# A change to a kernel

A Trainium2 kernel in Tile. Each change is traced through the code before it is run; then its result is given, and at the end why.

## The inputs

From the reference program:

~~~python
D_MODEL = 1024
BATCH = 1
SEQ = 256
DEPTH = 2
CTX_LEN = 256
GRID_W = 64
HEAD_DIM = 64
MIX_W = D_MODEL
A_HEADS = D_MODEL // (4 * HEAD_DIM)
A_DK = HEAD_DIM // 2
A_DV = HEAD_DIM
A_W = A_HEADS * HEAD_DIM
B_HEADS = 3 * D_MODEL // (8 * HEAD_DIM)
B_KV_HEADS = 2
B_W = B_HEADS * HEAD_DIM
B_KV_W = B_KV_HEADS * HEAD_DIM
C_HEADS = 3 * D_MODEL // (8 * HEAD_DIM)
C_W = C_HEADS * HEAD_DIM
WIN_H = 8
WIN_W = 16
Q_BLOCK = 128
ROPE_THETA = 10000.0
EPS = 1e-6
SPLIT_SIZES = (A_W, A_W, A_W, A_W, B_W, B_KV_W, B_KV_W, B_W, C_W, C_W, C_W, C_W)
IN_W = sum(SPLIT_SIZES)
N_MIXERS = 2
RMS_EPS = 1e-6
LN_EPS = 1e-5
GMLP_EXPAND = 2
GMLP_WIDTH = GMLP_EXPAND * D_MODEL
GMLP_CHUNK = 128
GMLP_GROUPS = 8
GMLP_GROUP_WIDTH = GMLP_WIDTH // GMLP_GROUPS
HEADS_PER_GROUP = D_MODEL // HEAD_DIM
DILATED_GROUPS = ((128, 1), (512, 4), (2048, 16))
N_DIL_GROUPS = len(DILATED_GROUPS)
ATTN_WIDTH = HEADS_PER_GROUP * HEAD_DIM
ATTN_BLOCK = 128
N_A_LAYERS = (DEPTH + 1) // 2
def setup_inputs(seed=0):
    out = dict(first_inputs(seed))
    for name, value in second_inputs(seed + 1).items():
        if name != "x":
            out[name + "_2"] = value
    return out
def setup_inputs(seed=0):
    import zlib
    import numpy as np
    out = dict(_drawn_inputs(seed))
    spreads = {}
    factors = {'norm_g': 4.282,
     'b_ada': 4.317,
     'diff_q_norm': 8.0,
     'diff_k_norm': 8.0,
     'lambda_q1': 5.256,
     'lambda_k1': 7.892,
     'lambda_q2': 8.0,
     'lambda_k2': 8.0,
     'diff_subln': 6.096,
     'gqa_q_norm': 8.0,
     'gqa_k_norm': 8.0,
     'nat_q_norm': 8.0,
     'nat_k_norm': 8.0,
     'nat_rpb': 8.0,
     'a_ln_b_2': 30.265,
     'norm_post_2': 4.885,
     'a_ln_g_2': 8.0,
     'a_b_s_2': 4.253}
    for name, (base, spread) in spreads.items():
        noise = np.random.default_rng([zlib.crc32(name.encode()), seed]).standard_normal(out[name].shape)
        drawn = base * np.exp(spread * noise) if base else spread * noise
        out[name] = jnp.asarray(drawn.astype(out[name].dtype))
    for name, factor in factors.items():
        out[name] = (out[name] * factor).astype(out[name].dtype)
    return out
~~~

## The kernel

This version passes the check below. Parts that the changes do not touch are left out, as marked.

~~~python
import math
from contextlib import ExitStack
import numpy as np
import concourse.bass as bass
import concourse.tile as tile
from concourse import mybir
from concourse.masks import make_identity
from concourse._compat import with_exitstack
F32 = mybir.dt.float32
F32R = mybir.dt.float32r
F16 = mybir.dt.float16
BF16 = mybir.dt.bfloat16
AF = mybir.ActivationFunctionType
ALU = mybir.AluOpType
AX = mybir.AxisListType
PSUM = bass.MemoryType.PSUM
P = 128
D = 1024
KC = D // P
EPS = 1e-6
LN_EPS = 1e-5
NEG = -1.0e30
BANKS = {"pj": 3, "sc": 2, "tr": 2}
NW, NRAW, NEARLY = 8, 3, 12
PSCALE = 2.0**14
PLAIN = ("", "", "", "")
HALF = ("", "g", "", "g")
MOST = ("g", "g", "", "g")
KINDS = ("A", "A", "B", "B", "C", "C", "C")
YCOL = (0, 128, 256, 448, 640, 768, 896)
class Line:
    def __init__(self):
        self.t = 0.0
        self.tasks = []
        self.free = {}
    def add(self, gen, delay=0.0, after=()):
        task = {"gen": gen, "at": self.t + delay, "delay": delay, "after": list(after), "done": None}
        self.tasks.append(task)
        return task
    def spend(self, us):
        self.t += us
    def at(self, task):
        if any(d["done"] is None for d in task["after"]):
            return None
        return max([task["at"]] + [d["done"] + task["delay"] for d in task["after"]])
    def step(self, task):
        try:
            d = next(task["gen"])
            task["after"] = []
            task["at"] = self.t + d
        except StopIteration:
            task["done"] = self.t
            self.tasks.remove(task)
    def poll(self):
        while True:
            for task in self.tasks:
                at = self.at(task)
                if at is not None and at <= self.t:
                    break
            else:
                return
            self.step(task)
    def finish(self, *tasks):
        while [x for x in (tasks or self.tasks) if x["done"] is None]:
            at, _, task = min(
                (self.at(x), i, x) for i, x in enumerate(self.tasks) if self.at(x) is not None
            )
            self.t = max(self.t, at)
            self.step(task)
    def take(self, what, n, of):
        held = self.free.setdefault(what, [0.0] * of)
        held.sort()
        if held[n - 1] > self.t:
            return False
        held[:n] = [math.inf] * n
        return True
    def give(self, what, n, later=0.0):
        held = self.free[what]
        for _ in range(n):
            held[held.index(math.inf)] = self.t + later
@with_exitstack
def tile_kernel(ctx, tc, a, out):
    nc = tc.nc
    per = ctx.enter_context(tc.tile_pool(name="per", bufs=1))
    wpool = ctx.enter_context(tc.tile_pool(name="wpool", bufs=1))
    sm = ctx.enter_context(tc.tile_pool(name="sm", bufs=1))
    hpool = ctx.enter_context(tc.tile_pool(name="hpool", bufs=1))
    scr = ctx.enter_context(tc.tile_pool(name="scr", bufs=1))
    psum = ctx.enter_context(tc.tile_pool(name="psum", bufs=1, space=PSUM))
    ident = per.tile([P, P], F32, name="ident")
    make_identity(nc, ident)
    mhalf = per.tile([P, 8], F32, name="mhalf")
    nc.gpsimd.memset(mhalf, -0.5)
    xs = per.tile([P, 2, D], F32, name="xs")
    ccol = per.tile([P, KC, 2], F32, name="ccol")
    gcols = per.tile([P, 2, KC], F32, name="gcols")
    nc.sync.dma_start(ccol, a["ccol"])
    nc.sync.dma_start(gcols, a["gcols"])
    line = Line()
    def urgent(n):
        def deco(f):
            def g(*p, **k):
                with tc.high_priority(n):
                    return f(*p, **k)
            return g
        return deco
    stage = [wpool, NRAW]
    def load_raw(src, q):
        pool, n = stage
        raw = pool.tile([P, 2, 512], F32, tag="raw", bufs=n, name="raw")
        w = src.shape[2]
        nk = 1024 // w
        flat = raw.rearrange("p k c -> p (k c)").rearrange("p (k c) -> p k c", c=w)
        nc.sync.dma_start(flat, src[:, nk * q : nk * q + nk, :])
        return raw
    def load_piece(src, q, how=""):
        w = src.shape[2]
        nk = 1024 // w
        flat = lambda t: t.rearrange("p k c -> p (k c)").rearrange("p (k c) -> p k c", c=w)
        raw = load_raw(src, q)
        hi = wpool.tile([P, 2, 512], F32R, tag="whi", bufs=NW, name="whi")
        lo = wpool.tile([P, 2, 512], F32R, tag="wlo", bufs=NW, name="wlo")
# ... lines 123 to 132 left out
    def load_w(src, how=PLAIN):
        return [c for q in range(src.shape[2] // P) for c in load_piece(src, q, how[q])]
    def mm3(ps, act, tb, w, c0, c1, k0=0, first=True, last=True, ks=range(KC)):
# ... lines 136 to 147 left out
    def rstd_of(ss, n, scale, eps, tag):
        ms = sm.tile([P, 8], F32, tag=tag + "m", bufs=4, name="ms")
        nc.gpsimd.tensor_scalar(ms[:, :n], ss, scale, eps, ALU.mult, ALU.add)
        rs = sm.tile([P, 8], F32, tag=tag + "r", bufs=4, name="rs")
        nc.gpsimd.tensor_tensor(rs[:, :n], ms[:, :n], mhalf[:, :n], ALU.pow)
        return rs[:, :n]
    def s512(name):
        return scr.tile([P, 512], F32, tag="s512", bufs=3, name=name)
    def bank(tag, name, shape=(P, 512)):
        return psum.tile(list(shape), F32, tag=tag, bufs=BANKS[tag], name=name)
    po_bank = psum.tile([P, 2, 2, P], F32, name="po_bank")
    po_next = [0]
    def po_slot():
        po_next[0] ^= 1
        return po_bank[:, po_next[0]]
    def x_act():
        return tuple(hpool.tile([P, KC, 256], F32R, tag=f"hx{t}", name=f"hx{t}") for t in "hl")
    def row_rstd(x, vec=False):
        ss = sm.tile([P, 2], F32, tag="hss", bufs=4, name="hss")
        for hf in range(2):
            junk = scr.tile([P, 512], BF16, tag="sq", bufs=1, name="junk")
            xh = x[:, hf * 512 : (hf + 1) * 512]
            if vec:
                nc.vector.tensor_tensor_reduce(junk, xh, xh, 1.0, 0.0, ALU.mult, ALU.add, ss[:, hf : hf + 1])
            else:
                nc.scalar.activation(junk, xh, AF.Square, accum_out=ss[:, hf : hf + 1])
        sst = sm.tile([P, 1], F32, tag="hst", bufs=4, name="hst")
        nc.vector.tensor_tensor(sst, ss[:, 0:1], ss[:, 1:2], ALU.add)
        return rstd_of(sst, 1, 1.0 / D, EPS, "h")
# ... lines 177 to 180 left out
        ps = bank("tr", "hps", (P, 4, P))
# ... lines 182 to 209 left out
    def row_halves(t, src):
        nc.sync.dma_start(t, src.partition_broadcast(P))
        return [t[:, hf * 512 : (hf + 1) * 512] for hf in range(2)]
    def y_to_act(c, tb, act, scale):
        hi, lo = act
        n = len(c)
        ps = bank("tr", "yps", (P, 4, P))
        for i, (src, _) in enumerate(c):
            nc.tensor.transpose(ps[:, i, :], src, ident)
        c0 = c[0][1]
        t = slice(tb * P, (tb + 1) * P)
        nc.scalar.mul(hi[:, c0 : c0 + n, t], ps[:, :n, :], scale)
        nc.vector.scalar_tensor_tensor(
            lo[:, c0 : c0 + n, t], ps[:, :n, :], scale, hi[:, c0 : c0 + n, t].bitcast(F32), ALU.mult, ALU.subtract
        )
    def split_v(dst, src, wk, eng=nc.vector):
        w = src.shape[-1]
        of = lambda t: t.rearrange("p (n m d) -> p n m d", m=dst.shape[2], d=64)
        v1, v2, v3 = (dst[:, :, :, i, :] for i in range(3))
        nc.scalar.copy(v1, of(src))
        r1 = of(wk.tile([P, 256], F32, tag="vr", bufs=1, name="vr")[:, :w])
        eng.tensor_tensor(r1, of(src), v1, ALU.subtract)
        nc.gpsimd.tensor_copy(v2, r1)
        nc.gpsimd.tensor_tensor(v3, r1, v2, ALU.subtract)
    @urgent(400)
    def softmax_t(pss, n, nm, sign, z, wk):
        nch = n // P
        pe = wk.tile([P, n], F32, tag="pe", bufs=2, name="pe")
        zs = [z] + [small(1, "zp", 4) for _ in pss[1:]]
        c = 0
        for ps, zz in zip(pss, zs):
            w = ps.shape[-1]
            nc.scalar.activation(pe[:, c : c + w], ps, AF.Exp, bias=nm, scale=sign, accum_out=zz)
            c += w
        for zz in zs[1:]:
            nc.gpsimd.tensor_tensor(z, z, zz, ALU.add)
        pp = wk.tile([P, 2, n], F16, tag="pp", bufs=2, name="pp")
        nc.scalar.mul(pp[:, 0, :], pe, PSCALE)
        nc.vector.scalar_tensor_tensor(pp[:, 1, :], pe, PSCALE, pp[:, 0, :], ALU.mult, ALU.subtract)
        pt = wk.tile([P, 2, nch, P], F16, tag="pt", bufs=3, name="pt")
        nc.sync.dma_start_transpose(
            out=pt.rearrange("p a c q -> p (a c) q"), in_=pp.rearrange("p a n -> p (a n)")
        )
        return pt
    @urgent(40)
    def scores(units):
        for i in range(3):
            for o, q, k in units:
                nc.tensor.matmul(o, q[i == 2], k[i == 1], start=(i == 0), stop=(i == 2))
    @urgent(80)
    def pv(ps, pt, vs):
        n = len(vs)
        for i, v in enumerate(vs):
            v = v.rearrange("p t d -> p (t d)")
            nc.tensor.matmul(ps, pt[:, 0, i, :], v[:, 0:128], start=(i == 0), stop=False)
            nc.tensor.matmul(ps[:, 64:128], pt[:, 0, i, :], v[:, 128:192], start=False, stop=False)
            nc.tensor.matmul(ps, pt[:, 1, i, :], v[:, 0:128], start=False, stop=(i == n - 1))
    def small(w, tag, bufs=4):
        return sm.tile([P, w], F32, tag=tag, bufs=bufs, name=tag)
    def first_block():
        with ExitStack() as st:
            pool = lambda name, **k: st.enter_context(tc.tile_pool(name=name, **k))
# ... lines 272 to 274 left out
            x1d = dr.tile([2, P, D], F32, name="x1d")
            def act_tiles(strm):
                if strm == "x":
                    return x_act()
                return tuple(hp.tile([P, KC, 256], F32R, tag=f"h{strm}{t}", name=f"h{strm}{t}") for t in "hl")
            H = {"x": act_tiles("x"), "c": act_tiles("c")}
            yc = [hp.tile([P, D], F32, name=f"yc{tb}") for tb in range(2)]
            ytok = [xs[:, 0, :], xs[:, 1, :], yc[0], yc[1]]
            consts = {}
            bcol = tb_.tile([P, 2, 3, KC], F32, name="bcol")
            nc.sync.dma_start(bcol, a["bcol"])
            nc.gpsimd.tensor_scalar(bcol[:, :, 1, :], bcol[:, :, 1, :], 1.0, None, ALU.add)
            th = tb_.tile([P, KC, 2], F32, name="cth")
            nc.scalar.activation(th, ccol, AF.Tanh, scale=0.5)
            csil = tb_.tile([P, KC, 2], F32, name="csil")
            nc.vector.scalar_tensor_tensor(csil, th, 1.0, ccol, ALU.add, ALU.mult)
            nc.vector.tensor_scalar(csil, csil, 0.5, None, ALU.mult)
            cst = tb_.tile([P, KC, 32], F32, name="cst")
            nc.vector.memset(cst, 0.0)
            nc.vector.tensor_copy(cst[:, :, 0:2], csil)
            sel = tb_.tile([P, 2], F32, name="sel")
            nc.vector.tensor_reduce(
                sel, ident.rearrange("p (a b) -> p b a", a=4)[:, 0:2, :], AX.X, ALU.add
            )
            mcol = [tb_.tile([P, 3, 2, KC], F32, name=f"mcol{l}") for l in range(2)]
            def ada(l, s):
                ps = bank("sc" if l == 0 and s < 4 else "pj", "adaps")
                for q in range(4):
                    raw = load_raw(a["w_ada"][l, s], q)
                    for k in (2 * q, 2 * q + 1):
                        r = slice(32 * (k % 4), 32 * (k % 4) + 32)
                        nc.tensor.matmul(
                            ps[r, :], cst[:, k, :], raw[:, k % 2, :], start=(k < 4), stop=(k >= 4)
                        )
                rows = s512("rows")
                nc.scalar.copy(rows, ps)
                cps = bank("tr", "cps", (P, 4, 2))
                for j in range(4):
                    nc.tensor.matmul(cps[:, j, :], rows[:, j * P : (j + 1) * P], sel, start=True, stop=True)
                k = slice(4 * (s % 2), 4 * (s % 2) + 4)
                o = mcol[l][:, s // 2, :, k].rearrange("p i k -> p k i")
                nc.vector.tensor_tensor(
                    o, cps, bcol[:, l, s // 2, k].unsqueeze(2).to_broadcast([P, 4, 2]), ALU.add
                )
                if s // 2 == 1:
# ... lines 320 to 322 left out
            def h_halves(l, blks, rstds, hfs):
                for hf in hfs:
                    for blk in blks:
                        act, i = (H["x"], 0) if blk < 2 else (H["c"], 1)
                        make_h_half(
                            ytok[blk], rstds[blk], hf, slice((blk % 2) * P, (blk % 2) * P + P), act,
                            mcol[l][:, 1, i, :], mcol[l][:, 0, i, :],
                        )
# ... lines 331 to 345 left out
            def slab_state(l, s, kd):
                vw = 64 if kd == "B" else 128
                qk = [wk.tile([P, 4, 2, P], F32R, tag="qk" + t, bufs=2, name="qk") for t in "hl"]
                qx = None
                if kd == "B":
                    qx2 = wk.tile([P, 2, 4, P], F32R, tag="aux", bufs=1, name="qx")
                    qx = [qx2[:, i] for i in range(2)]
                vt = wk.tile([P, 4, vw // 64, 3, 64], BF16, tag="vt", bufs=2, name="vt")
                bias = None
                if kd == "C":
                    bias = wk.tile([P, 2, 2, 256], F32, tag="aux", bufs=1, name="rpb")
                    for hh in range(2):
                        for tb in range(2):
                            nc.sync.dma_start(bias[:, hh, tb, :], a["rpb"][l, 2 * (s - 4) + hh, tb])
                return qk, qx, vt, bias, {}
            def project(l, s, kd, S, blk, w, tabs, gtab, subt):
                qw = 192 if kd == "B" else 128
                vw = 64 if kd == "B" else 128
                gw = 192 if kd == "B" else 128
                d = 32 if kd == "A" else 64
                qk, qx, vt, bias, gates = S
                strm, tb = ("x", blk) if blk < 2 else ("c", blk - 2)
                full = strm == "x" or l == 0
                act = H[strm]
                ps = bank("pj", "pj")
                c0 = 0 if full else qw
                c1 = 512 if full else 256 + vw
                mm3(ps[:, : c1 - c0], act, tb, w, c0, c1)
                pj = wk.tile([P, 512], F32, tag="ev", bufs=4, name="ev")
# ... lines 375 to 377 left out
                sq = scr.tile([P, 256], F32, tag="sq", bufs=1, name="sq")
                nc.scalar.activation(sq[:, c0:256], ps[:, : 256 - c0], AF.Square)
                ss = small(8, "ss")
                nc.vector.tensor_reduce(
                    ss[:, :ng], sq[:, c0:256].rearrange("p (g d) -> p g d", d=d), AX.X, ALU.add
                )
                rs = rstd_of(ss[:, :ng], ng, 1.0 / d, EPS, "q")
                if full:
                    tg = wk.tile([P, 192], F32, tag="tg", bufs=1, name="tg")
                    nc.scalar.activation(tg[:, :gw], pj[:, cg : cg + gw], AF.Tanh, scale=0.5)
                    gt_ = wk.tile([P, 192], F32, tag=f"gate{blk}", bufs=2 if blk < 2 else 1, name="gate")
                    nc.vector.scalar_tensor_tensor(
                        gt_[:, :gw], tg[:, :gw], 1.0, pj[:, cg : cg + gw], ALU.add, ALU.mult
                    )
                    if kd == "A":
# ... lines 393 to 398 left out
                fin = wk.tile([P, 320], F32, tag="fin", bufs=2, name="fin")
                if strm == "x" and kd != "C":
                    t1 = wk.tile([P, 256], F32, tag="t1", bufs=1, name="t1")
                    t2 = wk.tile([P, 256], F32, tag="t2", bufs=1, name="t2")
# ... lines 403 to 407 left out
                    for i in range(2):
                        nc.vector.tensor_tensor(hv(fin, i), hv(t1, i), hv(t2, 1 - i), ALU.add)
                else:
                    times_tab(nc.vector, kd, fin, qn, gtab[kd], full)
                if kd == "B":
                    nc.gpsimd.tensor_copy(fin[:, 256:320], fin[:, 192:256])
                wins = (0, 192, 128) if kd == "B" else (0, 128)
                tp = bank("tr", "tp", (P, 4, P))
                b0 = 0 if full else 1
                for i, c in enumerate(wins):
                    if i == 1 or full:
                        nc.tensor.transpose(tp[:, i, :], fin[:, c : c + P], ident)
                parts = [(tp[:, b0:2, :], [t[:, blk, b0:2, :] for t in qk])]
                if kd == "B" and full:
                    parts.append((tp[:, 2, :], [t[:, blk, :] for t in qx]))
                for src, (hi, lo) in parts:
                    nc.scalar.copy(hi, src)
                    nc.vector.tensor_tensor(lo, src, hi.bitcast(F32), ALU.subtract)
            def attend(l, s, kd, S, blk, lam):
                d = 32 if kd == "A" else 64
                qk, qx, vt, bias, gates = S
                strm, tb = ("x", blk) if blk < 2 else ("c", blk - 2)
                kb0 = 0 if strm == "x" else 2
                nk = (4 - kb0) * P
                yt = ytok[blk]
                gate = gates[blk]
                if kd == "A":
                    prs = [[(64 * hh + 32 * m, qk, hh) for m in range(2)] for hh in range(2)]
                elif kd == "B":
                    prs = [[(0, qk, 0), (64, qk, 0)], [(0, qx, 0)]]
                else:
                    prs = [[(0, qk, 0), (64, qk, 1)]]
                for ip, pr in enumerate(prs):
                    n = len(pr)
                    us, scs = [], []
                    for r0, qt, vh in pr:
                        sc_ = bank("sc", "sc")
                        r = slice(r0, r0 + d)
                        us.append((
                            sc_[:, :nk],
                            [t[r, blk, 0, :] if qt is qk else t[r, blk, :] for t in qt],
                            [t[r, kb0:4, 1, :] for t in qk],
                        ))
                        scs.append(sc_)
                    scores(us)
                    po = po_slot()
                    z = small(2, "z", 6)
                    for i, (r0, qt, vh) in enumerate(pr):
                        ps = scs[i][:, :nk]
                        nm = small(1, "nm")
                        if kd == "C" and strm == "x":
                            m1, m2 = small(1, "m1"), small(1, "m2")
                            nc.vector.tensor_reduce(m1, ps[:, 256:], AX.X, ALU.max)
                            nc.vector.tensor_tensor_reduce(
                                ps[:, :256], ps[:, :256], bias[:, i, tb, :], 1.0, m1, ALU.add, ALU.max, m2
                            )
                            nc.vector.tensor_scalar(nm, m2, -1.0, None, ALU.mult)
                        else:
                            nc.vector.tensor_reduce(nm, ps, AX.X, ALU.max, negate=True)
                        pt = softmax_t([ps], nk, nm, 1.0, z[:, i : i + 1], wk)
                        pv(po[:, i, :], pt, [vt[:, kb, vh] for kb in range(kb0, 4)])
                    rz = small(2, "rz", 6)
                    nc.vector.reciprocal(rz[:, :n], z[:, :n])
                    ov = wk.tile([P, 2, 64], F32, tag="ov", bufs=2, name="ov")
                    nc.vector.tensor_reduce(
                        ov[:, :n, :], po[:, :n, :].rearrange("p m (t d) -> p m d t", t=2), AX.X, ALU.add
                    )
                    if kd == "A":
                        lr = small(1, "lr")
                        nc.gpsimd.tensor_tensor(lr, rz[:, 1:2], lam, ALU.mult)
                        nc.vector.tensor_scalar(ov[:, 1, :], ov[:, 1, :], lr, None, ALU.mult)
                        od = wk.tile([P, 64], F32, tag="od", bufs=2, name="od")
# ... lines 480 to 482 left out
                        oq = wk.tile([P, 64], F32, tag="oq", bufs=1, name="oq")
                        so = small(1, "so")
                        nc.scalar.activation(oq, od, AF.Square, scale=1.0 / PSCALE, accum_out=so)
                        ro = rstd_of(so, 1, 1.0 / 64, EPS, "o")
                        c = slice(64 * ip, 64 * ip + 64)
                        nc.vector.scalar_tensor_tensor(
                            yt[:, YCOL[s] + 64 * ip : YCOL[s] + 64 * ip + 64], od, ro, gate[:, c],
# ... lines 490 to 498 left out
            def h_all(l, blk):
                rs = {blk: row_rstd(ytok[blk])}
                h_halves(l, (blk,), rs, (0, 1))
            def y_out(ya, blk, cs_):
                yt = ytok[blk]
                y_to_act(
                    [(yt[:, c * P : (c + 1) * P], c) for c in cs_], blk % 2,
                    ya["x" if blk < 2 else "c"], 0.5 / PSCALE,
                )
            gd = [dr.tile([2, KC, P], F32, name=f"gd{l}") for l in range(2)]
            def gates_out(l):
                ps = bank("tr", "gps")
                nc.tensor.transpose(ps[0:16, 0:P], mcol[l][:, 2, :, :].rearrange("p i k -> p (i k)"), ident)
                g = s512("grow")[0:16, 0:P]
                nc.scalar.copy(g, ps[0:16, 0:P])
                nc.sync.dma_start(gd[l].rearrange("i k p -> (i k) p"), g)
            def gates_of(l, i):
                return row_halves(
                    scr.tile([P, D], F32, tag="rowb", bufs=1, name="gtb"), gd[l][i].rearrange("k p -> (k p)")
                )
            def residual(l, blk):
                if l == 0:
                    load_x((blk,))
                else:
                    nc.sync.dma_start(ytok[blk], x1d[blk])
            def out_proj(l, blk, ya, ws, gt):
                strm, tb = ("x", blk) if blk < 2 else ("c", blk - 2)
                for n in range(2):
                    c = slice(n * 512, (n + 1) * 512)
                    ps = bank("pj", "ops")
                    mm3(ps, ya[strm], tb, ws[n], 0, 512)
                    o = ytok[blk][:, c]
                    nc.vector.tensor_tensor(ps, ps, gt[n], ALU.mult)
                    nc.vector.tensor_tensor(o, o, ps, ALU.add)
                    if l == 0 and strm == "x":
                        nc.sync.dma_start(x1d[tb, :, c], o)
            def load_x(blks):
                for blk in blks:
                    src = a["x" if blk < 2 else "ctx"]
                    nc.sync.dma_start(ytok[blk], src[(blk % 2) * P : (blk % 2) * P + P, :])
            with tc.tile_pool(name="stage", bufs=1) as early:
# ... lines 540 to 555 left out
            for nm, w in (("cosA", 32), ("sinA", 32), ("cosB", 64), ("sinB", 64)):
                t = tb_.tile([P, 2, w], F32, name=nm)
                nc.sync.dma_start(t, a[nm])
                consts[nm] = t
            for l in range(2):
                gains = tb_.tile([P, 448], F32, tag="gains", name="gains")
# ... lines 562 to 565 left out
                lp = tb_.tile([P, 2, 32], F32, tag="lp", name="lp")
                nc.vector.tensor_tensor(lp, lamv[:, 0:2, :], lamv[:, 2:4, :], ALU.mult)
                ld = tb_.tile([P, 2], F32, tag="ld", name="ld")
                nc.vector.tensor_reduce(ld, lp, AX.X, ALU.add)
                le = tb_.tile([P, 2], F32, tag="le", name="le")
                nc.scalar.activation(le, ld, AF.Exp)
                lam = tb_.tile([P, 1], F32, tag="lam", name="lam")
                nc.vector.tensor_tensor(lam, le[:, 0:1], le[:, 1:2], ALU.subtract)
                nc.vector.tensor_scalar(lam, lam, float(np.float32(lam_init)), None, ALU.add)
                for c0, c1, f in ((0, 32, 32.0**-0.5), (64, 128, 0.125), (192, 256, 0.125), (320, 448, 1.0 - lam_init)):
                    nc.vector.tensor_scalar(gains[:, c0:c1], gains[:, c0:c1], f, None, ALU.mult)
# ... lines 577 to 582 left out
                for kd, n, dd in (("A", 2, 32), ("B", 2, 64)):
                    for cn in ("cos", "sin"):
                        t = tb_.tile([P, 2, n, dd], F32, tag=cn + kd + "t", name=cn + kd + "t")
# ... lines 586 to 594 left out
                for s in range(7):
                    kd = KINDS[s]
                    w = w0 if l == 0 and s == 0 else load_w(a["w_in"][l, s], PLAIN if l else MOST)
                    S = slab_state(l, s, kd)
# ... lines 599 to 663 left out
    def post_add(tb, parts, npost, dst=None):
        ssp = small(4, "pss", 2)
        ts = []
        for i, (ps, c) in enumerate(parts):
            w = ps.shape[-1]
            junk = scr.tile([P, 512], BF16, tag="sq", bufs=1, name="junk")
            nc.scalar.activation(junk[:, :w], ps, AF.Square, accum_out=ssp[:, i : i + 1])
            ts.append(s512("otmp")[:, :w])
            nc.vector.tensor_tensor(ts[i], ps, npost[:, c], ALU.mult)
            if i:
                nc.vector.tensor_tensor(ssp[:, 0:1], ssp[:, 0:1], ssp[:, i : i + 1], ALU.add)
        rs = rstd_of(ssp[:, 0:1], 1, 1.0 / D, EPS, "p")
        for t, (_, c) in zip(ts, parts):
            nc.vector.scalar_tensor_tensor(xs[:, tb, c], t, rs, xs[:, tb, c], ALU.mult, ALU.add)
            if dst is not None:
                nc.sync.dma_start(dst[tb * P : (tb + 1) * P, c], xs[:, tb, c])
    def row(t, src):
        nc.sync.dma_start(t, src.partition_broadcast(P))
        return t
    def gmlp(hx):
        with ExitStack() as st:
            pool = lambda name, **k: st.enter_context(tc.tile_pool(name=name, **k))
            wk = pool("gwk", bufs=1)
            gp = pool("gp", bufs=1)
            lng = gp.tile([P, 2048], F32, name="lng")
            nc.sync.dma_start(lng, a["ln_g"][0].partition_broadcast(P))
            lnb = gp.tile([P, 2048], F32, name="lnb")
            nc.sync.dma_start(lnb, a["ln_b"][0].partition_broadcast(P))
            bs = gp.tile([P, 8], F32, name="bs")
            nc.sync.dma_start(bs, a["b_s"])
            ws = gp.tile([P, 8, P], F32, name="ws")
# ... lines 695 to 700 left out
            vn = [gp.tile([P, 2048], F32, name=f"vn{tb}") for tb in range(2)]
            st6 = [gp.tile([P, 4, 6], F32, name=f"st6_{tb}") for tb in range(2)]
            vws = {}
            for s, tb in ((0, 0), (1, 0), (0, 1), (1, 1), (2, 0), (2, 1), (3, 0), (3, 1)):
                    if tb == 0:
                        vws[s] = load_w(a["a_w_in"][s], HALF if s < 2 else PLAIN)
                    w = vws[s]
                    pj = bank("pj", "pj")
                    mm3(pj, hx, tb, w, 0, 512)
                    c = slice(s * 512, (s + 1) * 512)
                    nc.scalar.activation(vn[tb][:, c], pj, AF.Gelu)
                    nc.vector.bn_stats(st6[tb][:, s, :], vn[tb][:, c])
            for tb in range(2):
                mv = sm.tile([P, 2], F32, tag="mv", bufs=2, name="mv")
                nc.vector.bn_aggr(mv, st6[tb])
                rs = rstd_of(mv[:, 1:2], 1, 1.0, LN_EPS, "l")
                for s in range(4):
                    c = slice(s * 512, (s + 1) * 512)
                    nc.vector.tensor_scalar(vn[tb][:, c], vn[tb][:, c], mv[:, 0:1], rs, ALU.subtract, ALU.mult)
                    nc.vector.tensor_tensor(vn[tb][:, c], vn[tb][:, c], lng[:, c], ALU.mult)
                    nc.vector.tensor_tensor(vn[tb][:, c], vn[tb][:, c], lnb[:, c], ALU.add)
            ya = tuple(gp.tile([P, 16, 256], F32R, name=t) for t in ("yh", "yl"))
            for g in range(8):
                w = load_w(a["a_w_in"][4 + g])
                for tb in range(2):
                    pj = bank("pj", "pj")
                    mm3(pj, hx, tb, w, 0, 512)
                    sv = bank("sc", "sv", (P, 256))
                    nc.tensor.matmul(
                        sv, ws[:, g, :], vn[tb][:, g * 256 : (g + 1) * 256], start=True, stop=True
                    )
                    gu = wk.tile([P, 256], F32, tag="gu", bufs=2, name="gu")
                    nc.scalar.activation(gu, pj[:, 0:256], AF.Gelu)
                    tz = wk.tile([P, 256], F32, tag="tz", bufs=2, name="tz")
                    nc.scalar.activation(tz, pj[:, 256:512], AF.Tanh, scale=0.5)
                    nc.vector.scalar_tensor_tensor(gu, sv, bs[:, g : g + 1], gu, ALU.add, ALU.mult)
                    nc.vector.scalar_tensor_tensor(tz, tz, 1.0, pj[:, 256:512], ALU.add, ALU.mult)
                    y = wk.tile([P, 256], F32, tag="gy", bufs=2, name="gy")
                    nc.vector.tensor_tensor(y, gu, tz, ALU.mult)
                    y_to_act([(y[:, i * P : (i + 1) * P], 2 * g + i) for i in range(2)], tb, ya, 0.5)
            npost = row(gp.tile([P, D], F32, name="npost"), a["npost"][0])
            pss = [[bank("sc", "ops")] for tb in range(2)]
            wo = lambda n, kh: load_w(a["a_w_out"][2 * n + kh])
            for kh in range(2):
# ... lines 745 to 748 left out
            for tb in range(2):
                pss[tb].append(bank("pj", "ops"))
                for kh in range(2):
                    mm3(pss[tb][1], ya, tb, w1[kh], 0, 512, k0=8 * kh, first=(kh == 0), last=(kh == 1))
                post_add(tb, [(pss[tb][n], slice(512 * n, 512 * n + 512)) for n in range(2)], npost)
                if tb == 0:
                    h2 = x_act()
                    npre = row_halves(gp.tile([P, D], F32, name="npre"), a["npre"][1])
                make_h_gain(tb, h2, npre)
            return h2
    def dilated(hx):
        with ExitStack() as st:
            pool = lambda name, **k: st.enter_context(tc.tile_pool(name=name, **k))
            wk = pool("dwk", bufs=1)
            dp = pool("dp", bufs=1)
            mask = dp.tile([P, 1152], F32, name="mask")
            nc.sync.dma_start(mask, a["dmask"])
            rope = {}
            for nm in ("cosD", "sinD"):
                rope[nm] = dp.tile([P, 2, 64], F32, name=nm)
                nc.sync.dma_start(rope[nm], a[nm])
            ya = tuple(dp.tile([P, KC, 256], F32R, name=t) for t in ("yh", "yl"))
            def proj(w, tb, n=512):
                pj = bank("pj", "pj")[:, :n]
                mm3(pj, hx, tb, w, 0, n)
                return pj
            def rotate(pj, w, tb):
                t2 = wk.tile([P, 512], F32, tag="t2", bufs=1, name="t2")[:, :w]
                fin = wk.tile([P, 512], F32, tag="fin", bufs=2, name="fin")[:, :w]
                v3 = lambda t: t.rearrange("p (g d) -> p g d", d=64)
                hv = lambda t, j: t.rearrange("p (g two h) -> p g two h", two=2, h=32)[:, :, j, :]
                tab = lambda nm: rope[nm][:, tb, :].unsqueeze(1).to_broadcast([P, w // 64, 64])
                for j in range(2):
                    st_ = rope["sinD"][:, tb, 32 * (1 - j) : 32 * (2 - j)].unsqueeze(1).to_broadcast([P, w // 64, 32])
                    nc.vector.tensor_tensor(hv(t2, j), hv(pj[:, :w], 1 - j), st_, ALU.mult)
                nc.vector.tensor_tensor(v3(fin), v3(pj[:, :w]), tab("cosD"), ALU.mult)
                nc.vector.tensor_tensor(fin, fin, t2, ALU.add)
                return fin
            def rotate_pe(fin, n, tb, qk, g0):
                tp = bank("tr", "tp", (P, 4, P))
                for i in range(n):
                    nc.tensor.transpose(tp[:, i, :], fin[:, i * P : (i + 1) * P], ident)
                line.spend(0.11 * n)
                hi, lo = (t[:, 2 * g0 : 2 * g0 + n, tb * P : (tb + 1) * P] for t in qk)
                nc.scalar.copy(hi, tp[:, :n, :])
                nc.vector.tensor_tensor(lo, tp[:, :n, :], hi.bitcast(F32), ALU.subtract)
                yield 1.6
            def attend(pr, tb, qk, v01, v2, gate):
                nkb = tb + 1
                nk = nkb * P
                madd = mask[:, 0:384] if tb == 0 else mask[:, 384:1152]
                cuts = [(0, 3)] if tb == 0 else [(0, 2), (2, 3)]
                z = small(2, "z", 6)
                yq = wk.tile([P, P], F32, tag="yq", bufs=2, name="yq")
                tiles = {}
                def head_scores(hh):
                    r = slice(64 * hh, 64 * hh + 64)
                    us = []
                    for g0, g1 in cuts:
                        sc_ = bank("sc", "sc")
                        tiles[hh, g0] = sc_[:, : (g1 - g0) * nk]
                        for g in range(g0, g1):
                            us.append((
                                sc_[:, (g - g0) * nk : (g - g0 + 1) * nk],
                                [t[r, 2 * g, tb * P : (tb + 1) * P] for t in qk],
                                [t[r, 2 * g + 1, 0:nk] for t in qk],
                            ))
                    return us
                pts = {}
                def soft(hh):
                    nm = 3.0e38
                    for g0, g1 in cuts:
                        ps, m = tiles[hh, g0], small(1, "nm")
                        nc.vector.tensor_tensor_reduce(
                            ps, ps, madd[:, g0 * nk : g1 * nk], -0.125, nm, ALU.add, ALU.min, m
                        )
                        nm = m
                    pts[hh] = softmax_t([tiles[hh, g0] for g0, _ in cuts], 3 * nk, nm, -1.0, z[:, hh : hh + 1], wk)
                if tb == 0:
                    while not line.take("sc", 2, 2):
                        yield 0.3
                    for u in zip(*[head_scores(hh) for hh in range(2)]):
                        scores(u)
                    line.spend(1.3)
                    for hh in range(2):
                        soft(hh)
                    line.give("sc", 2, 3.5)
                    yield 6.0
                else:
                    for hh in range(2):
                        while not line.take("sc", 2, 2):
                            yield 0.3
                        for u in head_scores(hh):
                            scores([u])
                        line.spend(1.4)
                        soft(hh)
                        line.give("sc", 2, 3.5)
                        if hh == 0:
                            yield 3.0
                    yield 3.0
                while not line.take("po", 1, 1):
                    yield 0.3
                po = po_slot()
                vs = lambda hh: [
                    (v01[:, g, kb, hh] if g < 2 else v2[:, kb, hh]) for g in range(3) for kb in range(nkb)
                ]
                pv(po[:, 0, :], pts[0], vs(0))
                line.spend(0.45 * nkb)
                yield 1.5 if tb == 0 else 3.0
                pv(po[:, 1, :], pts[1], vs(1))
                line.spend(0.45 * nkb)
                line.give("po", 1, 1.2)
                rz = small(2, "rz", 6)
                nc.vector.reciprocal(rz, z)
                ov = wk.tile([P, 2, 64], F32, tag="ov", bufs=2, name="ov")
                nc.vector.tensor_reduce(ov, po.rearrange("p m (t d) -> p m d t", t=2), AX.X, ALU.add)
                for hh in range(2):
                    c = slice(64 * hh, 64 * hh + 64)
                    nc.vector.scalar_tensor_tensor(
                        yq[:, c], ov[:, hh, :], rz[:, hh : hh + 1], gate[:, c], ALU.mult, ALU.mult
                    )
                yield 3.0
                y_to_act([(yq, pr)], tb, ya, 0.5 / PSCALE)
                line.spend(0.11)
                yield 1.5
            ys = [None, None]
            def pair(pr, last):
                qk = [wk.tile([P, 6, 256], F32R, tag="qk" + t, bufs=2, name="qk") for t in "hl"]
                v01 = wk.tile([P, 2, 2, 2, 3, 64], BF16, tag="v01", bufs=2, name="v01")
                v2 = wk.tile([P, 2, 2, 3, 64], BF16, tag="v2", bufs=2, name="v2")
                turned, gates = {}, {}
                def qkv(i, tb):
                    pj = proj(ws[i], tb)
                    fin = rotate(pj, 512 if i == 0 else 256, tb)
                    if i == 1:
                        split_v(v01[:, :, tb], pj[:, 256:512], wk)
                    turned[i, tb] = line.add(rotate_pe(fin, 4 - 2 * i, tb, qk, 2 * i), 3.5)
                def vz(tb):
                    pj = proj(ws[2], tb, 256)
                    split_v(v2[:, tb : tb + 1], pj[:, :P], wk)
                    tg = wk.tile([P, P], F32, tag="tg", bufs=1, name="tg")
                    nc.scalar.activation(tg, pj[:, P:], AF.Tanh, scale=0.5)
                    gates[tb] = wk.tile([P, P], F32, tag=f"gate{tb}", bufs=2, name="gate")
                    nc.vector.scalar_tensor_tensor(gates[tb], tg, 1.0, pj[:, P:], ALU.add, ALU.mult)
                    after = [turned[i, b] for i in range(2) for b in range(tb + 1)] + [y for y in ys if y]
                    ys[tb] = line.add(attend(pr, tb, qk, v01, v2, gates[tb]), 0.0, [x for x in after if x["done"] is None])
                ws = {}
                for i in range(2):
# ... lines 897 to 904 left out
            npost = row(dp.tile([P, D], F32, name="npost"), a["npost"][1])
            ws = [load_w(a["b_w_out"][n]) for n in range(2)]
            part = {}
            for tb, n in ((0, 0), (0, 1), (1, 0)):
                part[tb, n] = bank("pj", "ops")
                mm3(part[tb, n], ya, tb, ws[n], 0, 512, ks=range(7))
            line.finish(ys[0])
            for n in range(2):
                mm3(part[0, n], ya, 0, ws[n], 0, 512, ks=(7,))
            post_add(0, [(part[0, n], slice(512 * n, 512 * n + 512)) for n in range(2)], npost, out)
            line.finish()
            mm3(part[1, 0], ya, 1, ws[0], 0, 512, ks=(7,))
            parts = [(part[1, 0], slice(0, 512))]
            for c0 in (512, 768):
                ps = bank("sc", "ops")[:, :256]
                mm3(ps, ya, 1, ws[1], c0 - 512, c0 - 256)
                parts.append((ps, slice(c0, c0 + 256)))
            post_add(1, parts, npost, out)
    hx = gmlp(first_block())
    with tc.manual_schedule(engines={mybir.EngineType.PE}):
        dilated(hx)
def _slabs(w, c=512):
    k, n = w.shape
    return np.ascontiguousarray(w.reshape(k // P, P, n // c, c).transpose(2, 1, 0, 3))
def _first_columns():
    r = lambda o, n: list(range(o, o + n))
    cols = []
    for i in range(2):
        for o in (0, 256, 512, 768):
            cols += r(o + 128 * i, 128)
    for i in range(2):
        cols += r(1024 + 192 * i, 192) + r(1408 + 64 * i, 64) + r(1536 + 64 * i, 64) + r(1664 + 192 * i, 192)
    for i in range(3):
        for o in (2048, 2432, 2816, 3200):
            cols += r(o + 128 * i, 128)
    return np.array(cols)
def _axial(d):
    nf = d // 4
    inv = np.float32(10000.0) ** (-np.arange(nf, dtype=np.float32) / np.float32(nf))
    t = np.arange(256)
    row = (t // 64).astype(np.float32)
    col = (t % 64).astype(np.float32)
    ang = np.concatenate([row[:, None] * inv, col[:, None] * inv], axis=-1).astype(np.float32)
    return np.cos(ang), np.sin(ang)
def _tables(cos, sin, scale=1.0):
    f = lambda m: np.ascontiguousarray(m.reshape(2, P, -1).transpose(1, 0, 2).astype(np.float32))
    return f(np.concatenate([cos, cos], -1)), f(np.concatenate([sin, -sin], -1))
def _layout(inp):
    g = lambda n: np.asarray(inp[n])
    f32 = np.float32
    A = {}
# ... lines 956 to 966 left out
    for l in range(2):
        dq, dk, bq, bk = (g(n)[l] for n in ("diff_q_norm", "diff_k_norm", "gqa_q_norm", "gqa_k_norm"))
        nq, nk, sl = (g(n)[l] for n in ("nat_q_norm", "nat_k_norm", "diff_subln"))
        gains.append(
            np.concatenate([dq, dk, bq, bk, nq, nk, np.tile(sl, 2)])
        )
    A["gains"] = np.stack(gains)
    A["lams"] = np.stack(
        [np.stack([g(n)[l] for n in ("lambda_q1", "lambda_q2", "lambda_k1", "lambda_k2")]) for l in range(2)]
    )
    t = np.arange(256)
    r, c = t // 64, t % 64
    dr = r[None, :] - r[:, None] + 7
    dc = np.clip(c[None, :] - c[:, None] + 15, 0, 30)
    c0 = np.clip(c - 8, 0, 48)
    win = (c[None, :] >= c0[:, None]) & (c[None, :] < c0[:, None] + 16)
    rpb = g("nat_rpb")[:, :, dr, dc]
    A["rpb"] = np.ascontiguousarray(np.where(win, rpb, f32(NEG)).reshape(2, 6, 2, P, 256).astype(f32))
    A["cosA"], A["sinA"] = _tables(*_axial(32))
    A["cosB"], A["sinB"] = _tables(*_axial(64))
    cols = list(range(2048, 4096))
    for i in range(8):
        cols += list(range(256 * i, 256 * i + 256)) + list(range(4096 + 256 * i, 4096 + 256 * i + 256))
    A["a_w_in"] = _slabs(g("a_w_in_2")[0][:, np.array(cols)])
    wo = g("a_w_out_2")[0]
    A["a_w_out"] = np.stack([_slabs(wo[1024 * kh : 1024 * kh + 1024, 512 * n : 512 * n + 512])[0]
                             for n in range(2) for kh in range(2)])
    A["ln_g"] = np.ascontiguousarray(g("a_ln_g_2"))
    A["ln_b"] = np.ascontiguousarray(g("a_ln_b_2"))
    A["w_s"] = np.ascontiguousarray(g("a_w_s_2")[0].transpose(2, 0, 1))
    A["b_s"] = np.ascontiguousarray(g("a_b_s_2")[0].T)
    A["npost"] = np.ascontiguousarray(g("norm_post_2"))
    qk, vz = [], []
    for p in range(8):
        blk = lambda i, j: list(range(3072 * i + 1024 * j + 128 * p, 3072 * i + 1024 * j + 128 * p + 128))
        qk += blk(0, 0) + blk(0, 1) + blk(1, 0) + blk(1, 1) + blk(2, 0) + blk(2, 1) + blk(0, 2) + blk(1, 2)
        vz += blk(2, 2) + blk(3, 0)
    w = g("b_w_in_2")[0]
    A["b_w_qk"] = _slabs(w[:, np.array(qk)]).reshape(8, 2, P, KC, 512)
    A["b_w_vz"] = _slabs(w[:, np.array(vz)], 256)
    A["b_w_out"] = _slabs(g("b_w_out_2")[0])
    inv = f32(1.0) / (f32(10000.0) ** (np.arange(0, 64, 2, dtype=f32) / f32(64)))
    ang = np.arange(256, dtype=f32)[:, None] * inv[None, :]
    A["cosD"], A["sinD"] = _tables(np.cos(ang), np.sin(ang))
    rel = t[:, None] - t[None, :]
    ms = []
    for win_, dil in ((128, 1), (512, 4), (2048, 16)):
        ok = (rel >= 0) & (rel <= win_) & (rel % dil == 0)
        ms.append(np.where(ok, f32(0), f32(NEG)))
    m0 = np.concatenate([m[:P, :P] for m in ms], 1)
    m1 = np.concatenate([m[P:, :] for m in ms], 1)
    A["dmask"] = np.ascontiguousarray(np.concatenate([m0, m1], 1).astype(f32))
    return A
def kernel(**inputs):
    import concourse.bacc as bacc
    from concourse.bass_utils import run_bass_kernel_spmd
    nc = bacc.Bacc("TRN2", target_bir_lowering=False, num_devices=1)
    A = _layout(inputs)
    arrays, aps = {}, {}
    for name, arr in A.items():
        arr = np.ascontiguousarray(arr)
        arrays[f"in_{name}"] = arr
        aps[name] = nc.dram_tensor(f"in_{name}", arr.shape, mybir.dt.from_np(arr.dtype), kind="ExternalInput").ap()
    out = nc.dram_tensor("out_x", (256, D), F32, kind="ExternalOutput").ap()
    with tile.TileContext(nc, schedule_with_timeline_sim=True) as tc:
        tile_kernel(tc, aps, out)
    r = run_bass_kernel_spmd(nc, [arrays], core_ids=[0])
    return r.results[0]["out_x"].reshape(1, 256, D)
~~~

## The check

Each version is built for the chip and then run in the instruction-level simulator with its race detector on. The run must end, and the outputs must be finite and agree with the reference within bounds. A version can fail by a data race, a semaphore race, a deadlock, NaN or inf, wrong values, a read of memory that it has not written, or a refusal by the build. The simulator fills memory that was never written with NaN and refuses most reads of bytes that still belong to an earlier tile. Tile gives a tile its slot at its first write; tiles of one tag take their slots in the order in which the code first writes them, while other ready work may be reordered; a deadlock over slots is found when the kernel is built. The race detector takes semaphore waits and drains, with what follows from them, as order. Queue order serves between TensorE's matmuls and transposes, except in the row-tile case below; on another engine it does not order a compute instruction's write after an earlier compute instruction's read, whatever the distance. It also counts as data races, when nothing orders them, two engines on one PSUM bank and 32-partition quadrant, reads included; two matmuls from different row tiles of one tiling mode into one bank and quadrant; and two Pool instructions in which different Q7 cores both read or both write the same 16 partitions, the cores being counted from each operand's start partition. A wait on an engine's compute instruction covers its earlier compute instructions. Most reads of SBUF or PSUM bytes last written under another tensor's name are refused, padding included.

## Change 1, to the kernel above

~~~diff
--- before.py
+++ after.py
@@ -797,38 +797,45 @@
                 nkb = tb + 1
                 nk = nkb * P
                 madd = mask[:, 0:384] if tb == 0 else mask[:, 384:1152]
-                cuts = [(0, 3)] if tb == 0 else [(0, 2), (2, 3)]
+                cuts = [(0, 1, 2)] if tb == 0 else [(0, 2), (1,)]
+                order = [g for gs in cuts for g in gs]
                 z = small(2, "z", 6)
                 yq = wk.tile([P, P], F32, tag="yq", bufs=2, name="yq")
                 tiles = {}
                 def head_scores(hh):
-                    r = slice(64 * hh, 64 * hh + 64)
-                    us = []
-                    for g0, g1 in cuts:
+                    us = {}
+                    for ic, gs in enumerate(cuts):
                         sc_ = bank("sc", "sc")
-                        tiles[hh, g0] = sc_[:, : (g1 - g0) * nk]
-                        for g in range(g0, g1):
-                            us.append((
-                                sc_[:, (g - g0) * nk : (g - g0 + 1) * nk],
-                                [t[r, 2 * g, tb * P : (tb + 1) * P] for t in qk],
-                                [t[r, 2 * g + 1, 0:nk] for t in qk],
-                            ))
+                        tiles[hh, ic] = sc_[:, : len(gs) * nk]
+                        for j, g in enumerate(gs):
+                            c, r0 = (4, 64 * hh) if g == 2 else (2 * hh, 64 * g)
+                            us[g] = (
+                                sc_[:, j * nk : (j + 1) * nk],
+                                [t[r0 : r0 + 64, c, tb * P : (tb + 1) * P] for t in qk],
+                                [t[r0 : r0 + 64, c + 1, 0:nk] for t in qk],
+                            )
                     return us
                 pts = {}
                 def soft(hh):
                     nm = 3.0e38
-                    for g0, g1 in cuts:
-                        ps, m = tiles[hh, g0], small(1, "nm")
+                    c = 0
+                    for ic, gs in enumerate(cuts):
+                        ps, m = tiles[hh, ic], small(1, "nm")
+                        w = len(gs) * nk
                         nc.vector.tensor_tensor_reduce(
-                            ps, ps, madd[:, g0 * nk : g1 * nk], -0.125, nm, ALU.add, ALU.min, m
+                            ps, ps, madd[:, c : c + w], -0.125, nm, ALU.add, ALU.min, m
                         )
                         nm = m
-                    pts[hh] = softmax_t([tiles[hh, g0] for g0, _ in cuts], 3 * nk, nm, -1.0, z[:, hh : hh + 1], wk)
+                        c += w
+                    pts[hh] = softmax_t(
+                        [tiles[hh, ic] for ic in range(len(cuts))], 3 * nk, nm, -1.0, z[:, hh : hh + 1], wk
+                    )
                 if tb == 0:
                     while not line.take("sc", 2, 2):
                         yield 0.3
-                    for u in zip(*[head_scores(hh) for hh in range(2)]):
-                        scores(u)
+                    us = [head_scores(hh) for hh in range(2)]
+                    for g0, g1 in ((0, 1), (1, 0), (2, 2)):
+                        scores([us[0][g0], us[1][g1]])
                     line.spend(1.3)
                     for hh in range(2):
                         soft(hh)
@@ -838,9 +845,10 @@
                     for hh in range(2):
                         while not line.take("sc", 2, 2):
                             yield 0.3
-                        for u in head_scores(hh):
-                            scores([u])
-                        line.spend(1.4)
+                        us = head_scores(hh)
+                        scores([us[0], us[1]])
+                        scores([us[2]])
+                        line.spend(1.0)
                         soft(hh)
                         line.give("sc", 2, 3.5)
                         if hh == 0:
@@ -850,7 +858,7 @@
                     yield 0.3
                 po = po_slot()
                 vs = lambda hh: [
-                    (v01[:, g, kb, hh] if g < 2 else v2[:, kb, hh]) for g in range(3) for kb in range(nkb)
+                    (v01[:, g, kb, hh] if g < 2 else v2[:, kb, hh]) for g in order for kb in range(nkb)
                 ]
                 pv(po[:, 0, :], pts[0], vs(0))
                 line.spend(0.45 * nkb)
@@ -999,7 +1007,9 @@
     qk, vz = [], []
     for p in range(8):
         blk = lambda i, j: list(range(3072 * i + 1024 * j + 128 * p, 3072 * i + 1024 * j + 128 * p + 128))
-        qk += blk(0, 0) + blk(0, 1) + blk(1, 0) + blk(1, 1) + blk(2, 0) + blk(2, 1) + blk(0, 2) + blk(1, 2)
+        for hh in (slice(0, 64), slice(64, 128)):
+            qk += blk(0, 0)[hh] + blk(1, 0)[hh] + blk(0, 1)[hh] + blk(1, 1)[hh]
+        qk += blk(2, 0) + blk(2, 1) + blk(0, 2) + blk(1, 2)
         vz += blk(2, 2) + blk(3, 0)
     w = g("b_w_in_2")[0]
     A["b_w_qk"] = _slabs(w[:, np.array(qk)]).reshape(8, 2, P, KC, 512)
@@ -1014,7 +1024,7 @@
         ok = (rel >= 0) & (rel <= win_) & (rel % dil == 0)
         ms.append(np.where(ok, f32(0), f32(NEG)))
     m0 = np.concatenate([m[:P, :P] for m in ms], 1)
-    m1 = np.concatenate([m[P:, :] for m in ms], 1)
+    m1 = np.concatenate([ms[g][P:, :] for g in (0, 2, 1)], 1)
     A["dmask"] = np.ascontiguousarray(np.concatenate([m0, m1], 1).astype(f32))
     return A
 def kernel(**inputs):
~~~

### Trace

1. The hunks, in order.
- `cuts` becomes tuples of group numbers, `[(0,1,2)]` for tb 0 and `[(0,2),(1,)]` for tb 1; `order` is new.
- `head_scores` returns a dict. Operands come from `qk` block `c`, partitions `r0:r0+64`; outputs go to "sc" banks (`bufs=2`).
- `soft` walks `madd` with a running column `c`.
- tb 0: `scores` pairs `(0,1),(1,0),(2,2)` across the two heads.
- tb 1: `scores([us[0], us[1]])`, then `scores([us[2]])`; `spend` 1.4 to 1.0.
- `vs` iterates `order`.
- Host: columns of `b_w_qk` are reordered; `m1` takes the order 0, 2, 1.

2. Layout of `qk`. `blk(i,j)` is group i; j is q, k, v. The new slab 0 holds four 128-column blocks: [q g0 h0 | q g1 h0], [k g0 h0 | k g1 h0], and the same two for h1. `rotate_pe(fin, 4, tb, qk, 0)` transposes them into blocks 0 to 3. Slab 1 is unchanged: q g2 and k g2 go to blocks 4 and 5, the v columns to `split_v`. For g<2, `(2*hh, 64*g)`: head 0 group 1 reads block 0 rows 64:128 as q, block 1 rows 64:128 as k. Head 1 group 0 reads blocks 2, 3, rows 0:64. For g=2, `(4, 64*hh)` equals the old read. Is the rotation disturbed? `rotate` views `pj` as `(g d)` with `d=64` and one broadcast table, so each 64-column head is rotated alike wherever it sits. The indices agree.

3. Mask and V order. tb 0: one cut, w = 384, `madd[:, 0:384]` is `m0` in order 0,1,2. tb 1: nk = 256; cut 0 has w = 512 and holds groups 0, 2; cut 1 has w = 256 and holds group 1. `m1` is [g0, g2, g1], 256 columns each, read at 0:512 and 512:768. `softmax_t` concatenates the same way, and `vs` with `order` = [0,2,1] gives six chunks g0 kb0, g0 kb1, g2, g2, g1, g1. Values line up; shapes, tags and pool sizes are unchanged.

4. Row tiles. The Trainium skill, "TensorE: Matmul & The Clock Gate", states that the row tile comes from the operands' start partition, and that matmuls on different row groups run concurrently. So r0 = 0 and r0 = 64 are two row tiles of one 64-row mode. The Trainium skill, "PSUM — Partial Sum Buffer", states that different row tiles must not write one bank at the same time and software must synchronise them. Every score output spans 128 partitions, so all four quadrants are involved. In the old code `r = slice(64*hh, ...)` depends on the head alone, and each bank belongs to one head. Every bank thus received one row tile per tile lifetime.

5. tb 0 by hand. Head 0 takes bank A, head 1 bank B; group g writes columns 128g:128g+128.
- Pair (0,1): `us[0][0]` bank A cols 0:128, row 0; `us[1][1]` bank B cols 128:256, row 64.
- Pair (1,0): `us[0][1]` bank A cols 128:256, row 64; `us[1][0]` bank B cols 0:128, row 0.
- Pair (2,2): bank A cols 256:384, row 0; bank B cols 256:384, row 64.
`scores` issues `for i in range(3): for o, q, k in units`, so the PE stream is A/0, B/64 three times, then A/64, B/0 three times, then A/0, B/64 three times. Inside a pair the banks differ. Across pairs, bank A gets row 0, row 64, row 0; bank B gets 64, 0, 64. The last A/0 matmul and the first A/64 matmul lie two instructions apart.

6. Does anything order A/0 before A/64? Printed between them is only the next `scores` call: no drain, no `add_manual_dep`, no read by another engine. `soft` runs after all three pairs. The two writes touch disjoint columns of one tile. The first A/64 matmul reads `qk` blocks 0, 1; its producer is `nc.scalar.copy(hi, ...)`, which follows transposes issued before any score matmul. A wait on it covers no score matmul. Moreover A/0 already read the same blocks, written by the same instructions. `tc.manual_schedule` on PE gives queue order, and the check excludes queue order across row tiles. This is the case it counts as a data race: different row tiles, one bank and quadrant. It lies in program order, so every schedule meets it, at pair 0, tb 0.

7. Accumulation bits in tb 0. `start=(i == 0)` clears only the bank of the output. Each group in a bank finishes its three matmuls before the next group there starts, and clearing bits leaves data. With ordered execution the sums would be right.

8. tb 1, head 0. `us[0]`: bank A cols 0:256, row 0. `us[1]`: bank B cols 0:256, row 64. `us[2]`: bank A cols 256:512, row `64*0` = 0. Each bank sees one row tile; clean, and 512 fp32 fills the bank exactly.

9. tb 1, head 1. `us[0]`: new bank tile, cols 0:256, r0 = 0. `us[1]`: other bank, r0 = 64. `us[2]`: first bank, cols 256:512, r0 = `64*1` = 64. The stream ends A/0, B/64, then A/64. Row 0 and row 64 again write one bank with no wait between: a second instance of the same race, met later.

10. Slot reuse and deadlock. Two "sc" tiles are allocated per `line.take("sc", 2, 2)`, as before. First writes come in allocation order: head 0 then head 1 for tb 0, cut 0 then cut 1 for tb 1. Reuse of a slot waits on the Exp reads of the earlier tile, which follow its matmuls. The smaller `spend` only shifts the emission order of `line` tasks; the driving lines of `pair` are left out and are not assumed.

11. Unwritten reads. tb 0 writes cols 0:384 of both banks and reads 0:384. tb 1 writes 512 and 256 columns and reads the same. `attend` still starts after `turned[i, b]` for all needed b. Operand dtypes and engines are as before, with start partitions 0 or 64.

12. Weighing. Layout, mask, V order, space and slots close at the lines quoted. The fault that remains is two row tiles writing one "sc" bank unordered, first between pairs (0,1) and (1,0) at tb 0, again at tb 1 head 1. A pass needs the builder to add a wait between these TensorE writes, and no printed line asks for one. The forecast is a data race on PSUM.

Verdict before the run: it fails with a data race (chance of passing: 14 in 100).

### Result

The version failed with a data race.

~~~text
PsumBankConflict: PSUM bank conflict (core 0): PE WRITE(sc_10323) and the earlier PE WRITE(sc_10323) both use PSUM bank 1, partitions 0-31, and nothing orders them: the earlier instruction is PE instruction #5746 and engine PE is only synchronized with PE instructions through #5688. PSUM collision: two Tensor Engine matmuls from different row tiles (stationary operands at SBUF partitions 0 and 64, tiling mode 64x128) write the same PSUM bank quadrant (partitions 0-127 and 0-127) without ordering. The PE array runs different row tiles of one tiling mode concurrently; on trn2 this is NRT error 1004 (PSUM_COLLISION) at 4 or more fp32 columns per matmul and silently wrong sums at 1-2 columns.
Prior Instruction I-10329 :  PE Matmult out=[dt.float32@sc_10323_set:[[512, 128], [1, 128]]] in=[dt.float32r@qk_10061_set+256:[[1536, 64], [1, 128]], dt.float32r@qk_10062_set:[[1536, 64], [1, 128]]] start_tensor_calc=False stop_tensor_calc=True tile_size=(64, 128) tile_position=(0, 0) 
Current Instruction I-10331 :  PE Matmult out=[dt.float32@sc_10323_set+128:[[512, 128], [1, 128]]] in=[dt.float32r@qk_10061_set+98560:[[1536, 64], [1, 128]], dt.float32r@qk_10061_set+98304:[[1536, 64], [1, 128]]] start_tensor_calc=True stop_tensor_calc=False tile_size=(64, 128) tile_position=(64, 0) 
~~~

## Trying a fix

Steps 5, 6 and 9 found it: I-10329 (partition 0) and I-10331 (partition 64) write `sc_10323`, columns 0:128 and 128:256, with PE synchronized only through #5688, before #5746. A repair must keep each bank to one row tile, at tb 0 and at tb 1 head 1.

~~~diff
--- before.py
+++ after.py
@@ -798,18 +798,19 @@
                 nk = nkb * P
                 madd = mask[:, 0:384] if tb == 0 else mask[:, 384:1152]
-                cuts = [(0, 1, 2)] if tb == 0 else [(0, 2), (1,)]
-                order = [g for gs in cuts for g in gs]
+                cuts = [[(0, 2), (1,)], [(0,), (2, 1)]]
+                order = (0, 2, 1)
                 z = small(2, "z", 6)
                 yq = wk.tile([P, P], F32, tag="yq", bufs=2, name="yq")
                 tiles = {}
-                def head_scores(hh):
+                def head_scores(hh, banks):
                     us = {}
-                    for ic, gs in enumerate(cuts):
-                        sc_ = bank("sc", "sc")
-                        tiles[hh, ic] = sc_[:, : len(gs) * nk]
+                    for ic, gs in enumerate(cuts[hh]):
+                        sc_ = banks[ic]
+                        o = len(cuts[0][ic]) * nk if tb == 0 and hh == 1 else 0
+                        tiles[hh, ic] = sc_[:, o : o + len(gs) * nk]
                         for j, g in enumerate(gs):
                             c, r0 = (4, 64 * hh) if g == 2 else (2 * hh, 64 * g)
                             us[g] = (
-                                sc_[:, j * nk : (j + 1) * nk],
+                                sc_[:, o + j * nk : o + (j + 1) * nk],
                                 [t[r0 : r0 + 64, c, tb * P : (tb + 1) * P] for t in qk],
                                 [t[r0 : r0 + 64, c + 1, 0:nk] for t in qk],
@@ -820,5 +821,5 @@
                     nm = 3.0e38
                     c = 0
-                    for ic, gs in enumerate(cuts):
+                    for ic, gs in enumerate(cuts[hh]):
                         ps, m = tiles[hh, ic], small(1, "nm")
                         w = len(gs) * nk
@@ -829,10 +830,11 @@
                         c += w
                     pts[hh] = softmax_t(
-                        [tiles[hh, ic] for ic in range(len(cuts))], 3 * nk, nm, -1.0, z[:, hh : hh + 1], wk
+                        [tiles[hh, ic] for ic in range(2)], 3 * nk, nm, -1.0, z[:, hh : hh + 1], wk
                     )
                 if tb == 0:
                     while not line.take("sc", 2, 2):
                         yield 0.3
-                    us = [head_scores(hh) for hh in range(2)]
+                    banks = [bank("sc", "sc") for _ in range(2)]
+                    us = [head_scores(hh, banks) for hh in range(2)]
                     for g0, g1 in ((0, 1), (1, 0), (2, 2)):
                         scores([us[0][g0], us[1][g1]])
@@ -846,5 +848,5 @@
                         while not line.take("sc", 2, 2):
                             yield 0.3
-                        us = head_scores(hh)
+                        us = head_scores(hh, [bank("sc", "sc") for _ in range(2)])
                         scores([us[0], us[1]])
                         scores([us[2]])
@@ -1024,5 +1026,5 @@
         ok = (rel >= 0) & (rel <= win_) & (rel % dil == 0)
         ms.append(np.where(ok, f32(0), f32(NEG)))
-    m0 = np.concatenate([m[:P, :P] for m in ms], 1)
+    m0 = np.concatenate([ms[g][:P, :P] for g in (0, 2, 1)], 1)
     m1 = np.concatenate([ms[g][P:, :] for g in (0, 2, 1)], 1)
     A["dmask"] = np.ascontiguousarray(np.concatenate([m0, m1], 1).astype(f32))
~~~

Bank 0 now receives only row 0 operands and bank 1 only row 64, in both branches. At tb 0 each holds 384 columns, at tb 1 at most 512. Both heads use order 0, 2, 1, so masks and V agree without extra SBUF. New at tb 0: both heads share two tiles, so ScalarE reads for head 0 meet VectorE writes for head 1 in one bank. Tile serializes such pairs, so a pass is likely. Chance of passing: 88 in 100.

The patched version passed the check.

The run confirms that no bank still takes unordered writes from two row tiles, at tb 0 or at tb 1 head 1; the patched version was not run on a chip. It cures the fault and keeps the pairings. "A repair must keep each bank to one row tile" is too strong: a wait between the writes would also do. Given up at tb 0: a bank per head, so VectorE on one head may wait for ScalarE on the other.

## Why change 1 failed

The rule is the check's, and the Trainium skill, "PSUM — Partial Sum Buffer", agrees: matmuls from different row tiles of one tiling mode must not write one bank and quadrant unsynchronised. Before the change, `r = slice(64 * hh, 64 * hh + 64)` and banks that each served one head gave every bank one row tile. The change takes `r0` from the group for groups 0 and 1 but still fills banks by head, so matmuls of both row tiles write one bank with no wait between them.

A chip is exposed as well: that page measures error 1004 from 4 fp32 columns up. Whether these writes do overlap on a chip was not run.

The trace in hindsight. Steps 5 and 6 decided it, and they hold: the failing run reported the transition from A/0 to A/64 that they traced.

That result settles the doubt in step 12: the builder added no wait between these writes.

In step 6, "at pair 0" rests on the left-out lines of `pair`. The message confirms tb 0 by the 128-column width, and the first pair is only likely. The claim that `tc.manual_schedule` gives queue order was assumed, and the instruction ids fit it.

The race in step 9 follows from the code but was not reported, since the run stopped at the earlier one. The patched version does not have it.

To carry over. When a change alters the start partition of matmul operands that fill only part of the array's rows, or regroups their outputs, list the row tile of every matmul that writes each PSUM tile, across consecutive calls and not only within one. Writes from different row tiles of one tiling mode to one bank and 32-partition quadrant need a wait or an explicit drain between them; queue order is not enough.
